# A change to a kernel

A Trainium2 kernel in raw Bass. Each change is traced through the code before it is run; then its result is given, and at the end why.

## The inputs

From the reference program:

~~~python
D_MODEL = 1024
BATCH = 1
SEQ = 512
DEPTH = 4
N_MIXERS = 3
SB_HEAD_DIM = 128
SB_HEADS = D_MODEL // SB_HEAD_DIM
DIFF_HALF_DIM = 128
DIFF_HEADS = D_MODEL // (2 * DIFF_HALF_DIM)
MEM_HEAD_DIM = 64
MEM_HEADS = 4
MEM_LEN = 256
MEM_WIDTH = MEM_HEADS * MEM_HEAD_DIM
MIX_WIDTH = D_MODEL
IN_WIDTH = 3 * MIX_WIDTH + MEM_WIDTH
OUT_IN_WIDTH = MIX_WIDTH + MEM_WIDTH
CONV_WIDTH = 3
D_FF = -(-8 * D_MODEL // (3 * 256)) * 256
BLOCK_Q = 128
N_DIFF = (DEPTH + 1) // 3
N_CONV = DEPTH // 3
NORM_EPS = 1e-6
HEAD_NORM_EPS = 1e-5
LAMBDA_STD = 0.1
DEPTH_2 = 1
D_A = D_MODEL
SGU_CHUNK = 128
SGU_GROUPS = 8
RWKV_HEAD = 64
D_B = D_MODEL
N_HEADS_B = D_B // RWKV_HEAD
LORA_W = _lora_dim(1.8, 0.5)
LORA_A = _lora_dim(1.8, 0.5)
LORA_G = _lora_dim(0.6, 0.8)
C_B = 3 * D_B + LORA_W + LORA_A + LORA_G
P_TOTAL = 2 * D_A + C_B + 2 * D_MODEL
D_FF_2 = 4 * D_MODEL
LN_EPS = 1e-5
GN_EPS = 64e-5
_first_inputs = second_inputs
_narrow_inputs = second_inputs
def setup_inputs(seed=0):
    out = dict(first_inputs(seed))
    for name, value in second_inputs(seed + 1).items():
        if name != "x":
            out[name + "_2"] = value
    return out
def setup_inputs(seed=0):
    import zlib
    import numpy as np
    out = dict(_drawn_inputs(seed))
    spreads = {}
    factors = {}
    for name, (base, spread) in spreads.items():
        noise = np.random.default_rng([zlib.crc32(name.encode()), seed]).standard_normal(out[name].shape)
        drawn = base * np.exp(spread * noise) if base else spread * noise
        out[name] = __import__('jax').numpy.asarray(drawn.astype(out[name].dtype))
    for name, factor in factors.items():
        out[name] = (out[name] * factor).astype(out[name].dtype)
    return out
~~~

## The kernel

This version passes the check below. Parts that the changes do not touch are left out, as marked.

~~~python
import math
from contextlib import ExitStack
import numpy as np
import concourse.bass as bass
from concourse import mybir
F32 = mybir.dt.float32
F32R = mybir.dt.float32r
ALU = mybir.AluOpType
ACT = mybir.ActivationFunctionType
AX = mybir.AxisListType
S_ = 512
D = 1024
# ... lines 13 to 19 left out
C_GATE = 2048 + 3360
# ... lines 21 to 52 left out
class Tally:
    def __init__(self, handle):
        self.handle, self.n, self.value, self.counted = handle, 0, {}, False
    def up(self, *keys, by=1):
        self.n += by
        for k in keys:
            self.value[k] = self.n
        return self.handle, by
    def at(self, key):
        return self.handle, self.value[key] if self.counted else 0
    def now(self):
        return self.handle, self.n
class Nothing:
    def then_inc(self, sem, by):
        return self
class Engine:
    def __init__(self, e):
        self.e, self.passed, self.table = e, {}, None
    def wait_ge(self, sem, value):
        if self.e is not None and self.passed.get(id(sem), 0) < value:
            self.passed[id(sem)] = value
            self.e.wait_ge(sem, value)
    def mm(self, out, l, r, start, stop, skip=False):
        return self.e.matmul(out, l, r, start=start, stop=stop, skip_group_check=skip) if self.e else Nothing()
    def tp(self, out, in_, ident):
        return self.e.transpose(out, in_, ident) if self.e else Nothing()
    def act(self, out, in_, func, scale=1.0, bias=0.0, accum=None):
        if not self.e:
            return Nothing()
        table = TABLES.get(func)
        if table and table != self.table:
            self.table = table
            if table == EXPSET:
                self.e.preload_act_table_set(EXPSET)
        if func == ACT.Copy:
            return self.e.activation(out, in_, func, scale=scale)
        return self.e.activation(out, in_, func, bias=bias, scale=scale, accum_out=accum)
    def tt(self, out, a, b, op):
        return self.e.tensor_tensor(out, a, b, op) if self.e else Nothing()
# ... lines 92 to 97 left out
    def cp(self, out, in_):
        return self.e.tensor_copy(out, in_) if self.e else Nothing()
# ... lines 100 to 119 left out
class Job:
    def __init__(self, name, W, l, c0, ncols, parts, post, width=256, form="T", ntok=4, norm=None, bank=None, needs=(), gives=(), arg=None, lat=0.0,
                 later=(), dve=0.69):
        self.name, self.W, self.l, self.c0, self.ncols, self.post = name, W, l, c0, ncols, post
        self.parts = []
        for k0, kc, src, a0 in parts:
            j = -(-kc // -(-kc // (USZ // width)))
            self.parts += [(k0 + x, min(j, kc - x), src, a0 + x) for x in range(0, kc, j)]
        self.width, self.form, self.ntok, self.norm, self.bank, self.needs, self.gives, self.arg = (
            width, form, ntok, norm, bank, tuple(needs), tuple(gives), arg)
        self.lat, self.later, self.dve = lat, tuple(later), dve
class Step:
    def __init__(self, name, *args, pe=0.0, lat=0.0, far=3.0, act=0.0, dve=0.0, pool=0.0, wait=0.15, gap=0.1, hold=False, needs=(),
                 gives=(), group=None, last=False):
        self.name, self.args, self.pe, self.lat, self.far, self.needs, self.gives = name, args, pe, lat, far, tuple(needs), tuple(gives)
        self.parts, self.wait, self.gap, self.hold = (act, dve, pool), wait, gap, hold
        self.group, self.last = group, last
def job_steps(job, grain=2):
    out = []
    for cg in range(job.c0, job.c0 + job.ncols, job.width):
        tiles = job.width // 128 if job.form == "T" else job.ntok
# ... lines 141 to 143 left out
        for pi, (k0, kc, src, a0) in enumerate(job.parts):
            for mi in range(tiles):
                for ka in range(0, kc, grain):
                    kb = min(ka + grain, kc)
                    last = mi == tiles - 1 and kb == kc
                    end = last and pi == len(job.parts) - 1
                    out.append(Step("mm", job, cg, pi, mi, ka, kb, pe=cols * (kb - ka), group=(job.name, cg, pi), last=last,
                                    needs=job.needs if cg == job.c0 and pi == 0 else job.later if pi else (),
                                    lat=job.lat if end else 0.0, act=tiles / 2 * 1.75 if end and job.form == "N" else 1.05 if mi == 0 and ka == 0 and grain > 1 else 0.0,
                                    dve=1.25 if mi == 0 and ka == 0 and not end else job.dve * tiles if end and job.form == "T" else 0.0,
                                    gives=job.gives if end and cg + job.width >= job.c0 + job.ncols else ()))
# ... lines 155 to 161 left out
def arrange(*chains, even=0):
    t, free, given, at, ready, holder, out = 0.0, [0.0] * 3, {}, [0] * len(chains), [0.0] * len(chains), None, []
    left = [sum(s.pe + s.lat for s in c) for c in chains]
    while any(i < len(c) for i, c in zip(at, chains)):
# ... lines 166 to 180 left out
        end = begin + s.pe
# ... lines 182 to 199 left out
def stick_steps(l, heads, u):
    out = []
    for h in heads:
        out += [Step("stick_scores", l, h, u, pe=2.2, far=0.0, needs=[("qkv", l, h // 2)] + ([("head", l, h - 2)] if h > 1 else []),
                     gives=[("scored", l, h)])]
        for b in range(3):
            out += [Step("stick_log", l, h, u, b, far=0.0, act=(1.9, 1.9, 1.25)[b], gives=[("ln", l, h, b)])]
        for b in range(3):
            out += [Step("stick_plus", l, h, u, b, far=0.0, wait=0.0, dve=(0.7, 0.7, 0.42)[b], pool=(0.3, 0.55, 0.3)[b], needs=[("ln", l, h, b)],
                         gives=[("log", l, h, b)])]
        for b in range(3):
            out += [Step("stick_high", l, h, u, b, far=0.0, wait=0.0, act=(0.6, 0.6, 0.35)[b], needs=[("log", l, h, b)], gives=[("high", l, h, b)])]
        for b in range(3):
            out += [Step("stick_low", l, h, u, b, far=0.0, wait=0.0, dve=(0.69, 0.69, 0.42)[b], needs=[("high", l, h, b)],
                         gives=[("split", l, h, b)])]
        out += [Step("stick_sums", l, h, u, pe=2.6, far=0.0, act=1.4, pool=1.0, needs=[("split", l, h, b) for b in range(3)],
                     gives=[("exp", l, h)]),
                Step("stick_values", l, h, u, pe=2.2, far=0.0, act=0.6, dve=0.69, needs=[("exp", l, h)] + ([("mem", l)] if h >= 4 else []),
                     gives=[("head", l, h)])]
    return out
def diff_steps(l, heads, u):
    out = []
    for h in heads:
        def scores(q):
            w = 0.27 * (q + 1)
            return [Step("diff_scores", l, h, q, 0, u, pe=0.22 * (q + 1), dve=w + 0.4, needs=[("qkv", l, h)] if q == 3 else []),
                    Step("diff_scores", l, h, q, 1, u, pe=0.22 * (q + 1), far=0.0, dve=w + 0.4, gap=0.6 + 0.11 * (q + 1),
                         gives=[("exp", l, h, q)] + ([("scored", l, h)] if q == 0 else []))]
# ... lines 228 to 234 left out
def mem_steps(l):
    out = []
    for n in range(4):
        out += [Step("mem_scores", l, n, pe=0.9, far=0.0, dve=1.6, gap=3.2, gives=[("mem_exp", l, n)], needs=[("mq", l)] if n == 0 else []),
                Step("mem_probs", l, n, far=0.0, wait=0.0, dve=1.8, needs=[("mem_exp", l, n)], gives=[("mem_probs", l, n)]),
# ... lines 240 to 244 left out
def out_jobs(l):
    W = ("w_o", l)
# ... lines 247 to 254 left out
def qkv_jobs(l):
    W, jobs = ("w_in", l), []
# ... lines 257 to 268 left out
def conv_jobs(l):
    W, jobs = ("w_in", l), []
    a = [(0, KT, "a", 0)]
    jobs.append(Job(("mq", l), W, l, 3 * D, 256, a, "mq", norm=2 * l, gives=[("mq", l)]))
    for g in range(4):
        jobs.append(Job(("cc", l, g), W, l, D + 256 * g, 256, a, "conv_c", norm=2 * l, arg=g))
        jobs.append(Job(("ch", l, g), W, l, 2 * D + 256 * g, 256, a, "conv_h", norm=2 * l, arg=g))
        jobs.append(Job(("cb", l, g), W, l, 256 * g, 256, a, "conv_b", norm=2 * l, arg=g, needs=[("mem", l)] if g >= 2 else [],
                        gives=[("head", l, 2 * g), ("head", l, 2 * g + 1)]))
    return jobs
def ffn_jobs(l, W1, W2, chunks, up0, gate, up, last, norm):
    jobs, c, end = [], 0, sum(chunks[-1])
    a = [(0, KT, "a", 0)]
    for f0, n in chunks:
        while c < min(f0 + n + 2, end):
            if gate:
                jobs.append(Job((gate, l, c), W1, l, 128 * c, 256, a, gate, norm=norm, arg=c))
            jobs.append(Job((up, l, c), W1, l, up0 + 128 * c, 256, a, up, norm=norm, arg=c))
# ... lines 287 to 293 left out
        done = f0 + n == end
        jobs.append(Job(("down", l, f0), W2, l, 0, D, parts, last if done else "add", norm=norm + 1))
    return jobs
def pair_steps(p, u):
    a = [(0, KT, "a", 0)]
    def proj(name, j, b):
        steps = job_steps(Job((name, p), ("w_in_2", 0), "r", C_RWKV + 1024 * j + 128 * p, 128, a, "shift", width=128, norm=9,
                              bank=[3 * u + b], arg=(name, j, p, u), dve=2.0), 1)
        steps[-1].far, steps[-1].gives = 0.0, (("shift", name, p),)
        return steps
    def vec(name, *args, **more):
        return Step(name, p, u, *args, far=0.0, **more)
    out = [Step("rw_begin", p, u)]
    out += proj("k", 1, 1)
    out += [vec("rw_lora", pe=2.6, dve=1.75, wait=1.9), vec("rw_unit", dve=0.5, gap=0.8, gives=[("kk2", p)])]
    out += proj("v", 2, 2)
    out += [Step("rw_square", p, u, pe=0.9, needs=[("kk2", p)]), vec("rw_norm", dve=0.68, gap=2.6, gives=[("inverse", p)])]
    out += proj("r", 0, 1)
    out += [Step("rw_turn_v", p, u, pe=0.45, needs=[("shift", "v", p)]),
            vec("rw_key", dve=2.0, needs=[("inverse", p)], gives=[("key", p)]),
            vec("rw_bonus", dve=1.45, needs=[("shift", "r", p), ("key", p)], gives=[("rk", p)]),
# ... lines 315 to 327 stand in the diff
        out += [vec("rw_step_a", ck, pe=0.25, dve=0.29, hold=True), vec("rw_step_b", ck, pe=0.6, dve=0.29, wait=-0.25, hold=True,
                                                                        lat=0.0 if ck < 7 else 1.2)]
    out += [vec("rw_out", pe=0.9, dve=0.75, gap=0.8, hold=True), Step("rw_var", p, u, pe=0.9, lat=1.6),
            vec("rw_end", dve=2.3, gives=[("end", p)])]
    return out
# ... lines 333 to 341 stand in the diff
def the_order():
    stages = []
    def stage(ring, *chains, even=0):
        stages.append((ring, arrange(*chains, even=even)))
    order_mem = [Step("load_mem")]
    for l in range(DEPTH):
        W = ("w_mem_kv", l)
        order_mem += job_steps(Job(("memk", l), W, l, 0, 256, [(0, KT, "mem", 0)], "memk", norm="mem", arg=l))
        order_mem += job_steps(Job(("memv", l), W, l, 256, 256, [(0, KT, "mem", 0)], "memv", form="N", ntok=2, norm="mem", arg=l))
        order_mem += [Step("mem_store", l)]
    load = [Step("begin", lat=12.0)] + [Step("load_x", k, pe=0.45, lat=1.5) for k in range(KT + 1)]
    stage([0, 1, 2, 3], load, order_mem[:9] + [Step("mem_norm")] + order_mem[9:13] + [Step("mem_lambda")] + order_mem[13:])
    stage([0], [Step("mem_first")])
    for l in range(DEPTH):
        norm = [Step("norm", 2 * l, pe=2.5, lat=4.0)]
# ... lines 357 to 364 left out
        both = arrange(*sides, main[:8] + norm + main[8:])
# ... lines 366 to 378 left out
    side += [Step("rw_store", p, far=0.0, dve=0.62, wait=0.7, hold=p == 7, needs=[("end", p)], gives=[("o", p)]) for p in range(8)]
# ... lines 380 to 388 left out
    held = jobs_steps(held_jobs(), 1)
# ... lines 390 to 399 left out
    order, plan, unit, bank = [], [], {}, {}
# ... lines 401 to 416 left out
            tile = (job.name, cg, mi if job.form == "T" else mi // 2)
# ... lines 418 to 423 left out
            order.append(("mm", job, cg, pi, mi, ka, kb, unit[key], bank[tile]))
# ... lines 425 to 448 left out
        self.product, self.turned, self.meansq, self.attended = t("product"), t("turned"), t("meansq"), t("attended")
        self.rw_product = [t(f"rw_product{u}") for u in range(2)]
        self.weight_hi, self.norm_hi, self.square, self.rstd = t("weight_hi"), t("norm_hi"), t("square"), t("rstd")
        self.act_evict, self.act_attn, self.act_value, self.act_turn = t("act_evict"), t("act_attn"), t("act_value"), t("act_turn")
        self.rw_act = [t(f"rw_act{u}") for u in range(2)]
        self.weight_lo, self.norm_lo, self.evict, self.operand_lo = t("weight_lo"), t("norm_lo"), t("evict"), t("operand_lo")
        self.dve_attn, self.dve_value = t("dve_attn"), t("dve_value")
        self.rw_dve = [t(f"rw_dve{u}") for u in range(2)]
# ... lines 457 to 460 left out
class Kernel:
    def __init__(self, d, m, P, sems, order, plan):
        self.d, self.m, self.P, self.S, self.order, self.plan = d, m, P, sems, order, plan
        self.c, self.v, self.st = m["c"], m["v"], m["st"]
        self.ident = m["c"][:, K_IDENT:K_IDENT + 128]
    def bank(self, b):
        return self.P[:, b, :]
    def const(self, k, n=128):
        return self.c[:, k:k + n]
    def vec(self, j, p):
        return self.v[:, 128 + 8 * j + p:129 + 8 * j + p]
# ... lines 472 to 485 left out
    def weights(self, u):
        W, k0, kc, c0, w = self.plan[u]
        s, n = u % NSLOT, kc * w
        return [self.m[x][s][:, 0:n].rearrange("p (k n) -> p k n", n=w) for x in ("hi", "lo")]
def tensor_program(e, K):
    m, P, S, c = K.m, K.P, K.S, K.c
    ident, bank = K.ident, K.bank
    freed = {}
    def take(*banks):
        for b in banks:
            if b in freed:
                tally, key = freed[b]
                e.wait_ge(*tally.at(key))
# ... lines 499 to 526 left out
    def mm(job, cg, pi, mi, ka, kb, u, b):
        hi, lo = K.weights(u)
        k0, kc, src, a0 = job.parts[pi]
        H, L = K.operand(src)
        last_part = pi == len(job.parts) - 1
        if pi == 0 and ka == 0 and (job.form == "T" or mi % 2 == 0):
            take(b)
        e.wait_ge(*S.weight_lo.at(u))
        signals = []
        if kb == kc and mi == (job.width // 128 if job.form == "T" else job.ntok) - 1:
            signals.append(("unit", u))
        for k in range(ka, kb):
            if src == "a":
                e.wait_ge(*S.norm_lo.at((job.norm, k0 + k)))
            elif src == "mem":
                e.wait_ge(*S.norm_lo.at(("mem", k0 + k)))
            elif src == "mix" or src == "mo":
                e.wait_ge(*S.dve_value.at((job.l, k0 + k)))
            else:
                e.wait_ge(*S.operand_lo.at((src, job.l, k0 + k)))
            first, last = pi == 0 and k == 0, last_part and k == kc - 1
            if job.form == "T":
                n = H.shape[-1]
                o = bank(b)[:, 0:n]
                wh, wl = hi[:, k, 128 * mi:128 * mi + 128], lo[:, k, 128 * mi:128 * mi + 128]
                e.mm(o, wl, H[:, a0 + k, :], first, False)
                e.mm(o, wh, L[:, a0 + k, :], False, False)
                t = e.mm(o, wh, H[:, a0 + k, :], False, last)
            else:
                o = bank(b)[:, 256 * (mi % 2):256 * (mi % 2) + 256]
                ah, al = H[:, a0 + k, 128 * mi:128 * mi + 128], L[:, a0 + k, 128 * mi:128 * mi + 128]
                e.mm(o, ah, lo[:, k, :], first and mi % 2 == 0, False, True)
                e.mm(o, al, hi[:, k, :], False, False, True)
                t = e.mm(o, ah, hi[:, k, :], False, last, True)
        if last_part and kb == kc and (job.form == "T" or mi % 2):
            tile = mi if job.form == "T" else mi // 2
            signals.append((job.name, cg, tile))
            freed[b] = (S.act_evict if job.form == "N" else S.evict, (job.name, cg, tile))
        if signals:
            t.then_inc(*S.product.up(*signals))
# ... lines 567 to 653 left out
        B, A, g = 2 + 3 * u, m["sA"][u], h // 2
# ... lines 655 to 696 left out
    def rw_free(u, j, tally, key):
        freed[3 * u + j] = (tally, key)
# ... lines 699 to 712 left out
    def rw_square(p, u):
        e.wait_ge(*S.rw_act[u].at((p, "kk2")))
        take(3 * u)
        e.mm(bank(3 * u), K.const(K_BONES), m["rw"][u]["S0"], True, True).then_inc(*S.rw_product[u].up((p, "kk2")))
# ... lines 717 to 726 left out
    def rw_decay(p, u):
# ... lines 728 to 731 left out
    def rw_turn(p, u, n):
        A = m["rw"][u]
# ... lines 734 to 748 left out
        for j in range(2):
            rw_free(u, j, S.rw_act[u], (p, "nat", 0))
    def rw_gram(p, u, n):
        A, js = m["rw"][u], ((2, 1), (0, 2))[n]
        src = (A["aa"], A["S2"])[n]
        e.wait_ge(*S.rw_dve[u].at((p, "kd")))
        for j in js:
            take(3 * u + j)
# ... lines 757 to 762 left out
        for h in range(2):
            rw_free(u, js[h], S.rw_dve[u], (p, "gram", n, h))
    def rw_first(p, u):
        A = m["rw"][u]
        take(3 * u, 3 * u + 1)
# ... lines 768 to 771 left out
                t = e.mm(o, A["KR"][rows, 0, 64 * ck:64 * ck + 64], A["aa"][rows, 64 * ck:64 * ck + 64], True, True, True)
        t.then_inc(*S.rw_product[u].up((p, "first")))
        rw_free(u, 0, S.rw_dve[u], (p, "first"))
        rw_free(u, 1, S.rw_dve[u], (p, "first"))
    def half(h, x):
        return slice(64 * (h ^ x), 64 * (h ^ x) + 64)
    def plain(a):
# ... lines 779 to 784 stand in the diff
                for x in range(2):
                    s, t = (h ^ x, x) if back else (x, h ^ x)
                    i = e.mm(P[64 * t:64 * t + 64, 3 * u + s, 64 * q:64 * q + 64], l(h, q, s), r(h, q, s), True, True, True)
        return i
    def rw_level_a(p, u, n):
        A = m["rw"][u]
# ... lines 791 to 827 stand in the diff
        return m["rw"][u]["nat"][:, n, :].rearrange("p (q f) -> p q f", f=128)
    def rw_init(p, u):
        A, vN = m["rw"][u], natural(u, 3)
        e.wait_ge(*S.rw_act[u].at((p, "nat", 2)))
        take(3 * u, 3 * u + 1)
        across(u, lambda h, q, s: A["LG"][64 * s:64 * s + 64, 1, h, q, 0:64],
               lambda h, q, s: vN[64 * s:64 * s + 64, q, 64 * h:64 * h + 64], False).then_inc(*S.rw_product[u].up((p, "U", 6)))
# ... lines 835 to 841 stand in the diff
            for h in range(2):
                for x in range(2):
                    t = e.mm(P[64 * h:64 * h + 64, 3 * u + 1 + x, 64 * q:64 * q + 64], kN(h, q, h ^ x), Z(h, q, h ^ x),
                             True, True, True)
        t.then_inc(*S.rw_product[u].up((p, "WT")))
# ... lines 847 to 853 stand in the diff
        rw_free(u, 0, S.rw_act[u], (p, "Ut"))
        rw_free(u, 1, S.rw_act[u], (p, "Ut"))
    def rw_step_a(p, u, ck):
        A, x, q = m["rw"][u], ck % 2, ck // 2
        rows, cs = slice(64 * x, 64 * x + 64), slice(64 * ck, 64 * ck + 64)
        hs = [slice(64 * h, 64 * h + 64) for h in range(2)]
        e.wait_ge(*S.rw_dve[u].at((p, "S", ck)))
        e.wait_ge(*S.rw_dve[u].at((p, "WT", 1)))
        e.wait_ge(*S.rw_act[u].at((p, "Ut")))
        take(3 * u + 1, 3 * u + 2)
        for h in range(2):
            e.mm(P[rows, 3 * u + 1 + h, 256:320], A["lwd"][hs[h], cs], A["St"][hs[h], :], True, True, True)
        for hr in hs:
            t = e.mm(P[hr, 3 * u + 1 + x, 64 * q:64 * q + 64], A["St"][hr, :], A["KR"][hr, 1, cs], True, False, True)
        t.then_inc(*S.rw_product[u].up((p, "Y", ck)))
    def rw_step_b(p, u, ck):
        A, x, q = m["rw"][u], ck % 2, ck // 2
# ... lines 871 to 897 left out
    def sgu_turn():
        e.wait_ge(*S.sgu_w_in.at(0))
        for b in range(2):
            take(4 + b)
            for i in range(4):
                t = e.tp(P[:, 4 + b, 128 * i:128 * i + 128], m["wsn"][:, 4 * b + i, :], ident)
            t.then_inc(*S.turned.up(("ws", b)))
            freed[4 + b] = (S.evict, ("ws", b))
    def sgu_mix(g):
# ... lines 907 to 909 left out
        take(b)
# ... lines 911 to 916 left out
    def finish():
        for k in range(KT):
            b = k % 4
            e.wait_ge(*S.evict.at(("y", k)))
            take(b)
            for q in range(4):
                t = e.tp(P[:, b, 128 * q:128 * q + 128], m["x"][:, k, 128 * q:128 * q + 128], ident)
            t.then_inc(*S.turned.up(("y", k)))
            freed[b] = (S.act_evict, ("y", k))
    todo = dict(load_mem=load_mem, load_x=load_x, norm=norm, mem_norm=mem_norm, mem_lambda=mem_lambda, mem_scores=mem_scores,
# ... lines 927 to 933 stand in the diff
        if name in todo:
            todo[name](*args)
def scalar_program(e, K):
    m, P, S, c, v, st = K.m, K.P, K.S, K.c, K.v, K.st
    bank = K.bank
    eps = lambda j: c[:, K_EPS + j:K_EPS + j + 1]
    def split_high(u):
# ... lines 941 to 946 left out
        e.act(m["hi"][s][:, 0:n], m["raw"][s][:, 0:n], ACT.Copy).then_inc(*S.weight_hi.up(u))
    def norm_tile(n, k):
        gc, x = GAIN[n], m["x"][:, k, :]
        def high():
            e.wait_ge(*S.evict.at(("x", n, k)))
            e.act(m["aH"][:, k, :], x, ACT.Copy, v[:, gc + k:gc + k + 1]).then_inc(*S.norm_hi.up((n, k)))
# ... lines 953 to 963 left out
    def load_mem():
# ... lines 965 to 985 left out
        for k in range(KT):
            o = P[:, (1 + k) % 8, 0:256]
            e.wait_ge(*S.turned.at(("mem", k)))
            e.act(m["memH"][:, k, :], o, ACT.Copy, v[:, 88 + k:89 + k]).then_inc(*S.norm_hi.up(("mem", k)))
# ... lines 990 to 995 left out
    def rsqrt2(key, R, o, rc, oc):
        e.wait_ge(*S.meansq.at(key))
        e.act(R, o, ACT.Ln, 1.0, eps(0)).then_inc(*S.rstd.up())
        first = S.rstd.now()
        e.act(rc, oc, ACT.Ln, 1.0, eps(0)).then_inc(*S.rstd.up((key, "read")))
        second = S.rstd.now()
        e.wait_ge(*first)
# ... lines 1003 to 1007 left out
    def mem_norm():
        e.wait_ge(*S.const_in.at(0))
        e.act(m["cR"][:, :], c[:, K_NTRI:K_NTRI + 256], ACT.Copy).then_inc(*S.act_evict.up("signs"))
# ... lines 1011 to 1016 left out
        mt = (cg - (0 if job.post in ("add", "x") else job.c0)) // 128 + tile
# ... lines 1018 to 1124 left out
        B, A = 2 + 3 * u, m["sA"][u]
# ... lines 1126 to 1128 left out
    def stick_values(l, h, u):
# ... lines 1130 to 1132 left out
        e.act(m["mixH"][:, h, :], bank(2 + 3 * u), ACT.Copy).then_inc(*S.act_value.up((l, h)))
# ... lines 1134 to 1138 left out
    def diff_turn(l, h, q, u):
# ... lines 1140 to 1143 left out
        e.act(m["dT"][u][:, 0:q + 1, 128 * q:128 * q + 128], P[:, 4 + 3 * u, 0:w].rearrange("p (j n) -> p j n", n=128),
              ACT.Copy).then_inc(*S.act_attn.up(("turned", l, h, q)))
    def diff_values(l, h, u):
        ds, dT = m["ds"][u], m["dT"][u]
        for f in range(2):
            e.wait_ge(*S.attended.at(("values", l, h, f)))
            e.act(ds[:, f, :], bank(2 + 3 * u + f), ACT.Copy).then_inc(*S.act_attn.up(("mixed", l, h, f)))
# ... lines 1151 to 1154 left out
    def diff_mean(l, h, u):
# ... lines 1156 to 1158 left out
        e.wait_ge(*S.act_attn.now())
        e.act(rs, rs, ACT.Exp, -0.5).then_inc(*S.act_attn.up(("inverse", l, h)))
        for f in range(2):
# ... lines 1162 to 1164 left out
            e.act(m["mixH"][:, 2 * h + f, :], ds_row(u, f), ACT.Copy).then_inc(*S.act_value.up((l, 2 * h + f)))
# ... lines 1166 to 1170 left out
    def rw_lora(p, u):
        A, done, mine = m["rw"][u], S.rw_product[u], S.rw_act[u]
        e.wait_ge(*done.at((p, "lora_w")))
        e.act(A["lwd"], bank(3 * u + 1), ACT.Sigmoid, 1.0, K.vec(1, p)).then_inc(*mine.up((p, "lwd")))
        e.wait_ge(*done.at((p, "lora_a")))
        e.act(A["aa"], bank(3 * u + 2), ACT.Sigmoid, 1.0, K.vec(2, p)).then_inc(*mine.up((p, "aa")))
        e.wait_ge(*done.at((p, "lora_g")))
        e.act(A["g"], bank(3 * u), ACT.Copy).then_inc(*mine.up((p, "g")))
    def rw_unit(p, u):
        A = m["rw"][u]
        e.wait_ge(*S.rw_dve[u].at((p, "kk")))
        e.act(A["S0"], A["kk"], ACT.Square).then_inc(*S.rw_act[u].up((p, "kk2")))
    def rw_norm(p, u):
        A, mine = m["rw"][u], S.rw_act[u]
        e.wait_ge(*S.rw_dve[u].at((p, "kk_norm")))
        e.act(A["S1"], A["S1"], ACT.Ln, 2.0 ** 20, eps(3)).then_inc(*mine.up())
        e.wait_ge(*mine.now())
        e.act(A["S1"], A["S1"], ACT.Exp, -0.5, eps(4)).then_inc(*mine.up((p, "kk_inv")))
    def rw_turn_v(p, u):
        e.wait_ge(*S.rw_product[u].at((p, "turn_v")))
        e.act(m["rw"][u]["nat"][:, 3, :], bank(3 * u + 2), ACT.Copy).then_inc(*S.rw_act[u].up((p, "nat3")))
    def rw_bonus(p, u):
        A, mine = m["rw"][u], S.rw_act[u]
        e.wait_ge(*S.rw_dve[u].at((p, "before")))
        e.act(A["S0"], A["S0"], ACT.Exp).then_inc(*mine.up((p, "e0")))
        e.wait_ge(*S.rw_dve[u].at((p, "k")))
        e.act(A["S1"], A["cs"], ACT.Exp).then_inc(*mine.up((p, "e1")))
    def rw_decay(p, u):
        A, mine = m["rw"][u], S.rw_act[u]
        e.wait_ge(*S.rw_dve[u].at((p, "bonus")))
        e.act(A["S2"], A["cs"], ACT.Exp, -1.0).then_inc(*mine.up((p, "e2")))
    def rw_turn(p, u, n):
        e.wait_ge(*S.rw_product[u].at((p, "turn", n)))
        out = m["rw"][u]["nat"][:, n, :]
        if n:
            e.act(out, bank(3 * u + (2, 0)[n - 1]), ACT.Copy).then_inc(*S.rw_act[u].up((p, "nat", n)))
        else:
            e.act(two(out), P[:, 3 * u:3 * u + 2, 0:256], ACT.Copy).then_inc(*S.rw_act[u].up((p, "nat", n)))
# ... lines 1209 to 1224 stand in the diff
    def rw_start(p, u):
        A, mine = m["rw"][u], S.rw_act[u]
        e.wait_ge(*S.rw_product[u].at((p, "Ut")))
        e.act(two(A["cs"]), P[:, 3 * u:3 * u + 2, 0:256], ACT.Copy).then_inc(*mine.up((p, "Ut")))
        e.wait_ge(*S.rw_dve[u].at((p, "S", 0)))
        e.act(A["SD"][:, :], A["St"][:, :], ACT.Copy, A["dc"][:, 0:1]).then_inc(*mine.up((p, "SD", 0)))
    def rw_step_b(p, u, ck):
        A = m["rw"][u]
        if ck < 7:
            e.wait_ge(*S.rw_dve[u].at((p, "S", ck + 1)))
            e.act(A["SD"][:, :], A["St"][:, :], ACT.Copy, A["dc"][:, ck + 1:ck + 2]).then_inc(*S.rw_act[u].up((p, "SD", ck + 1)))
    def even(x, n):
        return x.rearrange("p (q x f) -> p q x f", x=2, f=64)[:, :, n, :]
    def rw_out(p, u):
        A, mine = m["rw"][u], S.rw_act[u]
        e.wait_ge(*S.rw_dve[u].at((p, "S", 8)))
        e.wait_ge(*S.rw_product[u].at((p, "O", 7)))
        e.act(even(A["r"], 0), P[:, 3 * u + 1, 0:256].rearrange("p (q f) -> p q f", f=64), ACT.Copy).then_inc(*mine.up((p, "O0")))
        e.wait_ge(*S.rw_dve[u].at((p, "centred")))
        e.act(A["k"], A["r"], ACT.Square).then_inc(*mine.up((p, "squared")))
    def rw_var(p, u):
        A, mine = m["rw"][u], S.rw_act[u]
        e.wait_ge(*S.rw_product[u].at((p, "var")))
        e.act(A["k"], bank(3 * u), ACT.Ln, 1.0 / 64, eps(2)).then_inc(*mine.up((p, "var_read")))
        e.wait_ge(*mine.now())
        e.act(A["k"], A["k"], ACT.Exp, -0.5).then_inc(*mine.up((p, "inv")))
    def rw_store(p):
# ... lines 1252 to 1255 left out
        e.act(m["bH"][:, p, :], m["o"][:, p, :], ACT.Copy).then_inc(*S.act_turn.up(("rw", p)))
# ... lines 1257 to 1259 left out
    def load_u(g):
        e.wait_ge(*S.held_in[g % 2].at(g))
        e.act(m["hold"][g % 2], m["hold"][g % 2], ACT.Gelu).then_inc(*S.act_turn.up(("u", g)))
# ... lines 1263 to 1265 left out
    def sgu_mix(g):
        e.wait_ge(*S.evict.at(("sgu_s", g)))
        e.act(m["aH"][:, g, :], (m["acc"], m["sq"])[g % 2][:, :], ACT.Copy).then_inc(*S.act_turn.up(("sgu", g)))
# ... lines 1269 to 1275 left out
    def sgu_inverse():
# ... lines 1277 to 1279 left out
        e.wait_ge(*S.act_turn.now())
        e.act(a[:, :, 2], a[:, :, 2], ACT.Exp, -0.5).then_inc(*S.act_turn.up("ln"))
    def finish():
        for k in range(KT):
            e.wait_ge(*S.turned.at(("y", k)))
            e.act(m["y"][:, :, 128 * k:128 * k + 128], bank(k % 4).rearrange("p (q n) -> p q n", q=4), ACT.Copy
                  ).then_inc(*S.act_evict.up(("y", k)))
    todo = dict(load_mem=load_mem, load_x=load_x, norm=norm, mem_norm=mem_norm, mem_lambda=mem_lambda, mem_scores=mem_scores, mem_turn=mem_turn,
# ... lines 1288 to 1290 left out
                rw_level_a=rw_level_a, rw_init=rw_init, rw_start=rw_start, rw_step_b=rw_step_b, rw_out=rw_out, rw_var=rw_var,
# ... lines 1292 to 1296 left out
def vector_program(e, K):
    m, P, S, c, v, st = K.m, K.P, K.S, K.c, K.v, K.st
    bank = K.bank
# ... lines 1300 to 1345 left out
        mt = (cg - (0 if job.post in ("add", "x") else job.c0)) // 128 + tile
# ... lines 1347 to 1529 left out
    def rw_lora(p, u):
        A, mine = m["rw"][u], S.rw_dve[u]
        e.wait_ge(*S.rw_act[u].at((p, "lwd")))
        e.ts(A["lwd"], A["lwd"], -math.exp(-0.5), None, ALU.mult).then_inc(*mine.up())
        e.wait_ge(*mine.now())
        e.wait_ge(*S.scan_in.at(0))
        e.scan(A["cs"], c[:, K_SCAN:K_SCAN + 512], A["lwd"]).then_inc(*mine.up((p, "cs")))
    def rw_unit(p, u):
        A, mine = m["rw"][u], S.rw_dve[u]
        e.wait_ge(*mine.at((p, "shifted", "k")))
        e.ts(A["kk"], A["k"], K.vec(3, p), None, ALU.mult).then_inc(*mine.up((p, "kk")))
    def rw_norm(p, u):
        A, mine = m["rw"][u], S.rw_dve[u]
        e.wait_ge(*S.rw_product[u].at((p, "kk2")))
        e.ts(A["S1"], bank(3 * u), 1e-24, None, ALU.max).then_inc(*mine.up((p, "kk_norm")))
    def rw_key(p, u):
        A, mine = m["rw"][u], S.rw_dve[u]
        e.wait_ge(*S.rw_act[u].at((p, "kk_inv")))
        e.tt(A["kk"], A["kk"], A["S1"], ALU.mult).then_inc(*mine.up((p, "unit")))
        e.wait_ge(*S.rw_act[u].at((p, "aa")))
        e.wait_ge(*mine.now())
        e.ts(A["S1"], A["aa"], 1.0, K.vec(4, p), ALU.subtract, ALU.mult).then_inc(*mine.up())
        e.wait_ge(*mine.now())
        e.stt(A["k"], A["S1"], 1.0, A["k"], ALU.add, ALU.mult).then_inc(*mine.up((p, "k")))
    def rw_bonus(p, u):
        A, mine = m["rw"][u], S.rw_dve[u]
        e.wait_ge(*mine.at((p, "shifted", "r")))
        e.wait_ge(*mine.at((p, "k")))
        e.stt(A["S2"], A["r"], K.vec(5, p), A["k"], ALU.mult, ALU.mult).then_inc(*mine.up((p, "rk")))
        e.wait_ge(*mine.at((p, "cs")))
        e.tt(A["S0"], A["cs"], A["lwd"], ALU.subtract).then_inc(*mine.up((p, "before")))
    def rw_decay(p, u):
        A, mine = m["rw"][u], S.rw_dve[u]
# ... lines 1563 to 1566 left out
        e.tt(A["KR"][:, 0, :], A["kk"], A["S0"], ALU.mult).then_inc(*mine.up((p, "KR0")))
    def rw_scale(p, u, n):
        A, mine = m["rw"][u], S.rw_dve[u]
        chunks = A["S1"].rearrange("p (n t) -> p n t", t=64)
# ... lines 1571 to 1574 left out
        e.tt(A["KR"][:, 1, :], A["r"], A["S1"], ALU.mult)
        e.cp(A["dc"], chunks[:, :, 63])
        e.stt(A["aa"], A["kk"], -1.0, A["aa"], ALU.mult, ALU.mult).then_inc(*mine.up())
        e.wait_ge(*mine.now())
        e.wait_ge(*S.rw_act[u].at((p, "e2")))
        e.tt(A["aa"], A["aa"], A["S2"], ALU.mult).then_inc(*mine.up((p, "nb")))
    def rw_gram(p, u, n):
        mask = c[:, K_LH:K_LH + 128].unsqueeze(1).to_broadcast([128, 4, 128])
        e.wait_ge(*S.rw_product[u].at((p, "gram", n)))
        for h in range(2):
            e.tt(m["rw"][u]["LG"][:, n, h], bank(3 * u + ((2, 1), (0, 2))[n][h]).rearrange("p (q f) -> p q f", f=128), mask,
                 ALU.mult).then_inc(*S.rw_dve[u].up((p, "gram", n, h)))
    def q8(x):
# ... lines 1588 to 1614 stand in the diff
            if n == 1:
                e.wait_ge(*S.rw_act[u].at((p, "e2")))
            else:
                e.wait_ge(*S.rw_product[u].at((p, "U", n - 1)))
            level_mask(u, (A["cs"], A["S1"])[(n + 1) % 2], n + 1).then_inc(*S.rw_dve[u].up((p, "X", n + 1)))
# ... lines 1620 to 1626 stand in the diff
        e.tt(Z, Z, bank(3 * u + 2), ALU.add).then_inc(*S.rw_dve[u].up((p, "Z", n)))
    def parity(x, n):
        return x.rearrange("p (q x f) -> p q x f", x=2, f=64)[:, :, n, :]
    def rw_solve(p, u):
        A, mine = m["rw"][u], S.rw_dve[u]
        e.wait_ge(*S.rw_product[u].at((p, "WT")))
        for x in range(2):
            e.cp(parity(A["lwd"], x), q8(P[:, 3 * u + 1 + x, 0:256])).then_inc(*mine.up((p, "WT", x)))
        e.memset(A["St"][:, :], 0.0).then_inc(*mine.up((p, "S", 0)))
    def rw_step_a(p, u, ck):
        A, q, rows = m["rw"][u], ck // 2, slice(64 * (ck % 2), 64 * (ck % 2) + 64)
        e.wait_ge(*S.rw_product[u].at((p, "Y", ck)))
        e.tt(A["Y"][rows, :].rearrange("p (h f) -> p h f", h=2), P[rows, 3 * u + 1:3 * u + 3, 256:320],
             A["cs"].rearrange("p (h q f) -> p h q f", h=2, f=64)[rows, ::1 - 2 * (ck % 2), q, :], ALU.add).then_inc(*S.rw_dve[u].up((p, "Y", ck)))
    def rw_step_b(p, u, ck):
        A = m["rw"][u]
        e.wait_ge(*S.rw_act[u].at((p, "SD", ck)))
        e.wait_ge(*S.rw_product[u].at((p, "S", ck)))
        e.stt(A["St"][:, :], P[:, 3 * u + 2 - ck % 2, 320:384], A["dc"][:, ck:ck + 1], A["SD"][:, :], ALU.mult, ALU.add
              ).then_inc(*S.rw_dve[u].up((p, "S", ck + 1)))
    def rw_out(p, u):
        A, mine = m["rw"][u], S.rw_dve[u]
        e.wait_ge(*S.rw_product[u].at((p, "O", 7)))
        e.cp(parity(A["r"], 1), q8(P[:, 3 * u + 2, 0:256])).then_inc(*mine.up((p, "O1")))
        e.wait_ge(*S.rw_product[u].at((p, "mean")))
        e.stt(A["r"], bank(3 * u), -1.0 / 64, A["r"], ALU.mult, ALU.add).then_inc(*mine.up((p, "centred")))
    def rw_end(p, u):
        A, mine = m["rw"][u], S.rw_dve[u]
        e.wait_ge(*S.rw_act[u].at((p, "inv")))
        e.stt(A["r"], A["r"], K.vec(6, p), A["k"], ALU.mult, ALU.mult).then_inc(*mine.up())
        e.wait_ge(*mine.now())
        e.stt(A["r"], A["r"], K.vec(7, p), A["v"], ALU.add, ALU.add).then_inc(*mine.up())
        e.wait_ge(*mine.now())
# ... lines 1660 to 1666 left out
    def sgu_turn():
        up = c[:, K_UP:K_UP + 128].unsqueeze(1).to_broadcast([128, 4, 128])
        for b in range(2):
            e.wait_ge(*S.turned.at(("ws", b)))
            e.tt(m["wsT"][:, 4 * b:4 * b + 4, :], bank(4 + b).rearrange("p (g i) -> p g i", g=4), up, ALU.mult
                 ).then_inc(*S.evict.up(("ws", b)))
    def sgu_stats(q):
# ... lines 1674 to 1678 left out
        e.wait_ge(*S.evict.now())
        e.aggr(ag, bs).then_inc(*S.evict.up(("aggr", q)))
    def sgu_norm(q, j):
# ... lines 1682 to 1686 left out
        e.wait_ge(*S.evict.now())
        e.stt(y, y, rs, m["lnb"][:, n], ALU.mult, ALU.add).then_inc(*S.evict.up(("ln", q, j)))
    def sgu_mix(g):
# ... lines 1690 to 1694 left out
        e.tt(ss, bank(4 + g % 2), m["hold"][g % 2], ALU.mult).then_inc(*S.evict.up(("sgu_s", g)))
# ... lines 1696 to 1702 left out
             ).then_inc(*S.operand_lo.up(("sgu", "s", g)))
    def finish():
        e.wait_ge(*S.rstd.at(11))
        for k in range(KT):
            x = m["x"][:, k, :]
            e.wait_ge(*S.evict.at(written[k]))
            e.stt(x, x, v[:, 200 + k:201 + k], m["R"][:, :], ALU.mult, ALU.mult).then_inc(*S.evict.up(("y", k)))
# ... lines 1710 to 1716 stand in the diff
    for name, *args in K.order:
        if name in todo:
            todo[name](*args)
def pool_program(e, K):
    m, S = K.m, K.S
    R = m["R"][:, :]
    def square_sum(n, k, acc, sq):
# ... lines 1724 to 1726 left out
        e.tt(acc, acc, sq, ALU.add).then_inc(*S.square_sum.up((n, k)))
# ... lines 1728 to 1737 left out
    def evict(job, cg, tile, b):
        key, post = (job.name, cg, tile), job.post
        mt = (cg - (0 if job.post in ("add", "x") else job.c0)) // 128 + tile
# ... lines 1741 to 1755 left out
        b, A = FLAT[n][0], m["sA"][u]
# ... lines 1757 to 1761 left out
        A = m["sA"][u]
# ... lines 1763 to 1770 left out
def sync_program(e, K):
    m, d, S = K.m, K.d, K.S
    def fetch(u):
        if u < len(K.plan):
            W, k0, kc, c0, w = K.plan[u]
# ... lines 1776 to 1901 left out
    def at(name, shape, dt=F32, off=None):
        n = 4 * int(np.prod(shape))
        o = pos[0] if off is None else off
        if off is None:
            pos[0] += (n + 63) // 64 * 64
        m[name] = nc.alloc_sbuf_tensor_at(name, [128] + list(shape), dt, offset=o)
        return o
# ... lines 1909 to 1965 left out
        at(n, sh, off=r[0])
# ... lines 1967 to 1975 left out
        rw = {n: m[f"{n}{u}"] for n in ("LG", "nat")}
# ... lines 1977 to 1995 left out
def second_order_program(nc, d):
    m = memory_map(nc)
    order, plan = the_order()
    with ExitStack() as ctx:
        psum = ctx.enter_context(nc.psum_tensor("P", [128, 8, 512], F32))
        S = Semaphores(lambda name: ctx.enter_context(nc.semaphore(name)))
        K = Kernel(d, m, psum, S, order, plan)
# ... lines 2003 to 2025 left out
def kernel(**inputs):
# ... lines 2027 to 2039 left out
    d["held"] = nc.dram_tensor("held_dram", (24, 128, S_), F32, kind="Internal").ap()
# ... lines 2041 to 2045 left out
~~~

## The check

Each version is built for the chip and then run in the instruction-level simulator with its race detector on. The run must end, and the outputs must be finite and agree with the reference within bounds. A version can fail by a data race, a semaphore race, a deadlock, NaN or inf, wrong values, a read of memory that it has not written, or a refusal by the build. The simulator fills memory that was never written with NaN and refuses most reads of bytes that still belong to an earlier tile.

## Change 1, to the kernel above

~~~diff
--- before.py
+++ after.py
@@ -315,13 +315,13 @@
             vec("rw_decay", pe=0.9, dve=1.4, hold=True, needs=[("rk", p)]), vec("rw_turn", 0, pe=0.6),
             vec("rw_scale", 0, dve=2.4, hold=True), vec("rw_turn", 1, pe=0.45), vec("rw_scale", 1, dve=0.7, hold=True),
             vec("rw_turn", 2, pe=0.45, lat=0.7), vec("rw_gram", 0, pe=0.9, dve=1.4), vec("rw_gram", 1, pe=0.9, dve=1.4, gap=-0.6, hold=True),
-            vec("rw_first", pe=0.6, dve=2.3, hold=True)]
+            vec("rw_first", pe=0.6, dve=2.3, gap=-0.85, hold=True)]
     for n in range(1, 6):
-        out += [vec("rw_level_a", n, pe=0.5 if n > 1 else 1.2, lat=0.85, dve=1.7 if n == 1 else 0.84 if n < 5 else 0.0,
-                    needs=[("T", p, n - 1)] if n > 1 else [])]
+        out += [vec("rw_level_a", n, pe=0.45, dve=0.84 if n < 5 else 0.0, needs=[("T", p, n - 1)] if n > 1 else []),
+                vec("rw_level_z", n - 1, pe=0.45, lat=0.5, dve=0.69, gives=[("Z", p, n - 1)])]
         if n < 5:
-            out += [vec("rw_level_b", n, pe=0.5, dve=0.7, needs=[("Z", p, n - 1)] if n > 1 else [], gives=[("T", p, n)])]
-        out += [vec("rw_level_c", n, pe=0.9, dve=0.7, needs=[("Z", p, n - 1)] if n > 1 else [], gives=[("Z", p, n)])]
+            out += [vec("rw_level_b", n, pe=0.45, dve=0.7, needs=[("Z", p, n - 1)], gives=[("T", p, n)])]
+    out += [vec("rw_level_c", 5, pe=0.9, dve=0.7, needs=[("Z", p, 4)], gives=[("Z", p, 5)])]
     out += [Step("rw_init", p, u, pe=0.5), vec("rw_solve", pe=0.5, dve=0.85, gap=-0.4, hold=True, needs=[("Z", p, 5)]),
             Step("rw_start", p, u, pe=0.5, lat=0.9)]
     for ck in range(8):
@@ -333,9 +333,9 @@
 def held_jobs():
     W, a = ("w_in_2", 0), [(0, KT, "a", 0)]
     return [Job("held_v", W, "s", D, D, a, "held_v", form="N", norm=9, arg=0),
-            Job("held_u", W, "s", 0, D, a, "held", norm=9, arg=8),
-            Job("held_b", W, "s", C_GATE + D, D, a, "held", norm=9, arg=16),
-            Job("held_a", W, "s", C_GATE, D, a, "held", norm=9, arg=24, gives=[("held",)])]
+            Job("held_u", W, "s", 0, D, a, "held", needs=[("end", 0)], norm=9, arg=8),
+            Job("held_b", W, "s", C_GATE + D, D, a, "held", needs=[("end", 2)], norm=9, arg=16),
+            Job("held_a", W, "s", C_GATE, D, a, "held", needs=[("end", 4)], norm=9, arg=24, gives=[("held",)])]
 def mix_jobs(name, Wp, src, needs, later):
     return [Job((name, "mix", mp), (Wp, 0), "s", 256 * mp, 256, [(0, KT, src, 0)], "mix_" + name, norm=9, arg=mp,
                 needs=needs, later=later, bank=[6, 7] if mp % 2 == 0 else [0, 1]) for mp in range(4)]
@@ -779,6 +779,8 @@
         return lambda h, q, s: a[64 * s:64 * s + 64, 256 * h + 64 * q:256 * h + 64 * q + 64]
     def paired(a):
         return lambda h, q, s: a[64 * s:64 * s + 64, 256 * (h ^ s) + 64 * q:256 * (h ^ s) + 64 * q + 64]
+    def turned(a):
+        return lambda h, q, s: a[64 * s:64 * s + 64, 128 * q + 64 * (h ^ s):128 * q + 64 * (h ^ s) + 64]
     def across(u, l, r, back):
         for q in range(4):
             for h in range(2):
@@ -791,37 +793,34 @@
         e.wait_ge(*S.rw_dve[u].at((p, "X", n)))
         e.wait_ge(*S.rw_dve[u].at((p, "T", n - 1)))
         take(3 * u, 3 * u + 1)
-        across(u, plain((A["cs"], A["S1"])[n % 2]), paired(A["k"]), False).then_inc(*S.rw_product[u].up((p, "U", n)))
+        across(u, plain((A["cs"], A["S1"])[n % 2]), turned(A["k"]), False).then_inc(*S.rw_product[u].up((p, "U", n)))
         rw_free(u, 0, S.rw_act[u], (p, "U", n))
         rw_free(u, 1, S.rw_act[u], (p, "U", n))
-        if n == 1:
-            take(3 * u + 2)
-            for q in range(4):
-                for x in range(2):
-                    t = e.mm(P[half(1, x), 3 * u + 2, 64 * q:64 * q + 64], paired(A["k"])(1, q, x), ident[half(0, x), half(0, x)],
-                             True, True, True)
-            t.then_inc(*S.rw_product[u].up((p, "Z0")))
-            rw_free(u, 2, S.rw_act[u], (p, "Z0"))
+    def rw_level_z(p, u, n):
+        A = m["rw"][u]
+        e.wait_ge(*S.rw_dve[u].at((p, "T", n)))
+        take(3 * u + 2)
+        for q in range(4):
+            t = e.tp(P[:, 3 * u + 2, 128 * q:128 * q + 128], A["k"][:, 128 * q:128 * q + 128], ident)
+        t.then_inc(*S.rw_product[u].up((p, "Z", n)))
+        rw_free(u, 2, S.rw_dve[u], (p, "Z", n))
     def rw_level_b(p, u, n):
         A = m["rw"][u]
         e.wait_ge(*S.rw_act[u].at((p, "U", n)))
         e.wait_ge(*S.rw_dve[u].at((p, "Z", n - 1)))
-        e.wait_ge(*S.rw_act[u].at((p, "Z0")))
         take(3 * u, 3 * u + 1)
-        across(u, plain(A["kk"]), paired(A["S0"]), True).then_inc(*S.rw_product[u].up((p, "dT", n)))
+        across(u, turned(A["kk"]), paired(A["S0"]), True).then_inc(*S.rw_product[u].up((p, "dT", n)))
         rw_free(u, 0, S.rw_dve[u], (p, "T", n))
         rw_free(u, 1, S.rw_dve[u], (p, "T", n))
     def rw_level_c(p, u, n):
         A = m["rw"][u]
         e.wait_ge(*S.rw_act[u].at((p, "U", n)))
         e.wait_ge(*S.rw_dve[u].at((p, "Z", n - 1)))
-        e.wait_ge(*S.rw_act[u].at((p, "Z0")))
         take(3 * u + 2)
         for q in range(4):
             for h in range(2):
                 for s in range(2):
-                    t = e.mm(P[64 * s:64 * s + 64, 3 * u + 2, 256 * h + 64 * q:256 * h + 64 * q + 64], paired(A["S0"])(h, q, s),
-                             plain(A["kk"])(h, q, s), True, True, True)
+                    t = e.mm(turned(P[:, 3 * u + 2, :])(h, q, s), paired(A["S0"])(h, q, s), turned(A["kk"])(h, q, s), True, True, True)
         t.then_inc(*S.rw_product[u].up((p, "dZ", n)))
         rw_free(u, 2, S.rw_dve[u], (p, "Z", n))
     def natural(u, n):
@@ -835,7 +834,7 @@
         rw_free(u, 0, S.rw_act[u], (p, "U", 6))
         rw_free(u, 1, S.rw_act[u], (p, "U", 6))
     def rw_solve(p, u):
-        kN, Z = plain(m["rw"][u]["nat"][:, 0, :]), plain(m["rw"][u]["kk"])
+        kN, Z = plain(m["rw"][u]["nat"][:, 0, :]), turned(m["rw"][u]["kk"])
         e.wait_ge(*S.rw_dve[u].at((p, "Z", 5)))
         take(3 * u + 1, 3 * u + 2)
         for q in range(4):
@@ -847,7 +846,7 @@
         rw_free(u, 1, S.rw_dve[u], (p, "WT", 0))
         rw_free(u, 2, S.rw_dve[u], (p, "WT", 1))
     def rw_start(p, u):
-        A, Z = m["rw"][u], plain(m["rw"][u]["kk"])
+        A, Z = m["rw"][u], turned(m["rw"][u]["kk"])
         e.wait_ge(*S.rw_act[u].at((p, "U", 6)))
         take(3 * u, 3 * u + 1)
         across(u, Z, paired(A["S0"]), True).then_inc(*S.rw_product[u].up((p, "Ut")))
@@ -927,7 +926,7 @@
                 mem_turn=mem_turn, mem_values=mem_values, stick_scores=stick_scores, stick_sums=stick_sums, stick_values=stick_values,
                 diff_scores=diff_scores, diff_turn=diff_turn, diff_values=diff_values, diff_mean=diff_mean,
                 rw_lora=rw_lora, rw_square=rw_square, rw_turn_v=rw_turn_v, rw_decay=rw_decay, rw_turn=rw_turn, rw_gram=rw_gram,
-                rw_first=rw_first, rw_level_a=rw_level_a, rw_level_b=rw_level_b, rw_level_c=rw_level_c, rw_init=rw_init,
+                rw_first=rw_first, rw_level_a=rw_level_a, rw_level_z=rw_level_z, rw_level_b=rw_level_b, rw_level_c=rw_level_c, rw_init=rw_init,
                 rw_solve=rw_solve, rw_start=rw_start, rw_step_a=rw_step_a, rw_step_b=rw_step_b, rw_out=rw_out, rw_var=rw_var, sgu_turn=sgu_turn,
                 sgu_mix=sgu_mix, finish=finish, mm=mm)
     for name, *args in K.order:
@@ -1209,16 +1208,13 @@
     def two(x):
         return x.rearrange("p (b f) -> p b f", b=2)
     def rw_level_a(p, u, n):
+        out = two(m["rw"][u]["S0"])
         e.wait_ge(*S.rw_product[u].at((p, "U", n)))
         if n > 1:
-            e.wait_ge(*S.rw_product[u].at((p, "dZ", n - 1)))
+            e.wait_ge(*S.rw_product[u].at((p, "dT", n - 1)))
         else:
             e.wait_ge(*S.rw_dve[u].at((p, "KR0")))
-        A = m["rw"][u]
-        e.act(two(A["S0"]), P[:, 3 * u:3 * u + 2, 0:256], ACT.Copy).then_inc(*S.rw_act[u].up((p, "U", n)))
-        if n == 1:
-            e.wait_ge(*S.rw_product[u].at((p, "Z0")))
-            e.act(A["kk"][:, 256:512], P[:, 3 * u + 2, 0:256], ACT.Copy).then_inc(*S.rw_act[u].up((p, "Z0")))
+        e.act(out, P[:, 3 * u:3 * u + 2, 0:256], ACT.Copy).then_inc(*S.rw_act[u].up((p, "U", n)))
     def rw_init(p, u):
         e.wait_ge(*S.rw_product[u].at((p, "U", 6)))
         e.act(two(m["rw"][u]["S0"]), P[:, 3 * u:3 * u + 2, 0:256], ACT.Copy).then_inc(*S.rw_act[u].up((p, "U", 6)))
@@ -1588,27 +1584,27 @@
         return x.rearrange("p (q f) -> p q f", f=64)
     def half(x, h):
         return x.rearrange("p (h q f) -> p h q f", h=2, f=64)[:, h]
-    def two(x):
-        return x.rearrange("p (b f) -> p b f", b=2)
+    def blocks(x):
+        return x.rearrange("p (q b f) -> p b q f", b=2, f=64)
     def eye(n):
         return c[:, K_EYE:K_EYE + 64].unsqueeze(1).to_broadcast([128, n, 64])
-    def level_mask(u, out, n, heads=2):
+    def level_mask(u, out, n):
         mask = c[:, K_LEV + 64 * n:K_LEV + 64 * n + 64].unsqueeze(1).to_broadcast([128, 4, 64])
-        for h in range(heads):
+        for h in range(2):
             t = e.tt(half(out, h), m["rw"][u]["LG"][:, 0, h, :, 0:64], mask, ALU.mult)
         return t
     def rw_first(p, u):
         A, mine = m["rw"][u], S.rw_dve[u]
         low = c[:, K_LOW:K_LOW + 64].unsqueeze(1).unsqueeze(1).to_broadcast([128, 2, 4, 64])
         e.wait_ge(*S.rw_product[u].at((p, "first")))
-        e.tt(A["k"].rearrange("p (b q f) -> p b q f", b=2, f=64), P[:, 3 * u:3 * u + 2, 0:256].rearrange("p b (q f) -> p b q f", f=64),
+        e.tt(blocks(A["k"]), P[:, 3 * u:3 * u + 2, 0:256].rearrange("p b (q f) -> p b q f", f=64),
              low, ALU.mult).then_inc(*mine.up((p, "first")))
         e.wait_ge(*mine.now())
         e.tt(q8(A["k"]), q8(A["k"]), eye(8), ALU.add).then_inc(*mine.up((p, "T", 0)))
         level_mask(u, A["S1"], 1).then_inc(*mine.up((p, "X", 1)))
-        level_mask(u, A["kk"], 0, 1).then_inc(*mine.up())
-        e.wait_ge(*mine.now())
-        e.tt(half(A["kk"], 0), half(A["kk"], 0), eye(4), ALU.add).then_inc(*mine.up((p, "Z", 0)))
+    def rw_level_z(p, u, n):
+        e.wait_ge(*S.rw_product[u].at((p, "Z", n)))
+        e.cp(m["rw"][u]["kk"], bank(3 * u + 2)).then_inc(*S.rw_dve[u].up((p, "Z", n)))
     def rw_level_a(p, u, n):
         A = m["rw"][u]
         if n < 5:
@@ -1620,7 +1616,7 @@
     def rw_level_b(p, u, n):
         T = m["rw"][u]["k"]
         e.wait_ge(*S.rw_product[u].at((p, "dT", n)))
-        e.tt(two(T), two(T), P[:, 3 * u:3 * u + 2, 0:256], ALU.add).then_inc(*S.rw_dve[u].up((p, "T", n)))
+        e.tt(blocks(T), blocks(T), P[:, 3 * u:3 * u + 2, 0:256].rearrange("p b (q f) -> p b q f", f=64), ALU.add).then_inc(*S.rw_dve[u].up((p, "T", n)))
     def rw_level_c(p, u, n):
         Z = m["rw"][u]["kk"]
         e.wait_ge(*S.rw_product[u].at((p, "dZ", n)))
@@ -1710,7 +1706,7 @@
     todo = dict(load_mem=load_mem, load_x=load_x, mem_norm=mem_norm, mem_lambda=mem_lambda, mem_scores=mem_scores, mem_probs=mem_probs,
                 mem_values=mem_values, stick_plus=stick_plus, stick_low=stick_low, stick_values=stick_values, diff_scores=diff_scores,
                 diff_probs=diff_probs, diff_mean=diff_mean, first_end=first_end, rw_lora=rw_lora, rw_unit=rw_unit,
-                rw_norm=rw_norm, rw_key=rw_key, rw_bonus=rw_bonus, rw_decay=rw_decay, rw_scale=rw_scale, rw_gram=rw_gram, rw_first=rw_first, rw_level_a=rw_level_a,
+                rw_norm=rw_norm, rw_key=rw_key, rw_bonus=rw_bonus, rw_decay=rw_decay, rw_scale=rw_scale, rw_gram=rw_gram, rw_first=rw_first, rw_level_a=rw_level_a, rw_level_z=rw_level_z,
                 rw_level_b=rw_level_b, rw_level_c=rw_level_c, rw_solve=rw_solve, rw_step_a=rw_step_a, rw_step_b=rw_step_b,
                 rw_out=rw_out, rw_end=rw_end, rw_store=rw_store, sgu_turn=sgu_turn, sgu_stats=sgu_stats,
                 sgu_norm=sgu_norm, sgu_mix=sgu_mix, finish=finish, split_low=split_low, evict=evict)
~~~

### Trace

1. Hunks in order.
- `pair_steps`: adds `rw_level_z` for n = 0..4, keeps `rw_level_b` for 1..4 and `rw_level_c` only for 5; new costs and gap.
- `held_jobs`: three jobs gain `needs` on `("end", 0/2/4)`.
- Tensor: adds `turned(a)` (column `128*q + 64*(h^s)`). `rw_level_a` reads `A["k"]` through it and loses the Z0 part. New `rw_level_z` transposes `k` into bank 3u+2. `rw_level_b`, `rw_level_c`, `rw_solve` and `rw_start` read `kk` through it, and waits on rw_act "Z0" go.
- Scalar `rw_level_a`: waits dT n-1 instead of dZ n-1; Z0 copy removed.
- Vector: `two` becomes `blocks`; `rw_first` loses its kk writes; `rw_level_z` copies bank 3u+2 to kk; `rw_level_b` adds through `blocks`. Both `todo` tables gain the name.

2. Layout of T in `k`. `across(..., back=False)` puts its result at partition half t = h^s in bank s, so b = h^t. `back=True` has s = h^x, t = x, bank s = h^t. Both give block b = h^(partition half). The old column was 256b+64q; `blocks` with "(q b f) -> p b q f" gives 128q+64b. `turned` reads half s at 128q+64(h^s), the same place. Example h=1, q=3, s=0: column 384+64 = 448, partitions 0..63; `rw_first` writes b=1, q=3 there. `eye(8)` goes on all eight 64-blocks, which does not depend on their order. Shapes [128,2,4,64] agree for output, PSUM input and `low`.

3. Does the transpose yield the Z which the readers expect? Block `k[:,128q:128q+128]` at half s', block b holds T(h = b^s', chunk s'). After the transpose it lies at half b = h^s', column block s' = h^b. That is `turned(kk)(h,q,b)`. The old head-0 and head-1 Z sat at half h^chunk, column 256h; only the column changes. In `rw_level_b`, l and r both start at half s = h^x, with S0 there holding U of chunk x, and the output goes to half x. So dT = Z^T U = T U, as before.

4. `rw_level_c(5)`: output `turned(P[:, 3u+2, :])(h,q,s)`, lhsT `paired(S0)` at half s, rhs `turned(kk)` at half s. Vector then does `Z + bank` element for element, and output and kk have the same columns. For h=1, q=0, s=1: output partitions 64..127, columns 0..63, with kk the same. Each (h,q,s) has its own block: at s=0 column 64h, at s=1 column 64(1-h). No overlap, and nothing accumulates onto a neighbour. Row half and column half are both s, so the two row tiles write disjoint quadrants of the bank.

5. `rw_solve`: `Z(h,q,h^x)` reads half h^x, column 128q+64x, where chunk x sits. `kN` is on the same half. `rw_start` passes Z to `across` with back=True, the same as level_b. Both are right.

6. Legality of the transpose: [128,128] into 128 fp32 columns, four to one 2 KiB bank. `finish` and `sgu_turn` use the same form. The Trainium skill's PSUM page says a first_mm clears bits, not data, so four complete transposes keep their data. `k` has all 512 columns written by `rw_first` before T0. The vector copy reads one full bank, with one PSUM input.

7. Z trips, n=0: PE waits T0 and takes bank 3u+2, last freed by rw_dve (p,"gram",1,1), since js for n=1 is (0,2). It signals product "Z",0; vector copies to kk and signals "Z",0. Could an older reader of kk still run? Vector's KR0 and aa reads precede its T0 increment, which PE waits for before the transposes whose product value vector waits for, and PE reads precede that product value. PE matmuls complete in program order, as the TensorE page says, so that closes.

8. Trip n=2: PE level_a 2 waits X2 and T1, and takes banks 0,1 freed by dve T1. level_z 1 waits T1, takes bank 2 freed by dve Z0, and transposes. Does the vector overwrite of kk meet `rw_level_b(1)`, which reads it? It waits product "Z",1, issued after dT1 on the same tally. level_b 2 waits act U2 and dve Z1, then reads kk and S0. Then vector T2 rewrites k after dT2, which is behind both readers of k (U2, Z1).

9. Last trip: level_a 5, level_z 4, no level_b, level_c 5. U5 goes to S0 after `dT 4`, the only remaining reader of U4, because level_c(4) is gone; dropping the dZ wait is therefore sound. level_c waits U5 and Z4. On the vector queue `tt(Z, Z, bank)` follows the Z4 copy by way of dZ5, whose PE issue waited Z4. Key "Z",5 comes only from level_c, so no key is recorded twice. `rw_init` rewrites S0 after product U6, later than dZ5.

10. First-trip S0 write: branch n=1 still waits `KR0`. X(n+1) waits product U n-1, the reader of that parity's buffer; for n=1 it waits `e2`, the read of cs. Both are unchanged. Does anything still wait on a removed key? act "Z0" and product "Z0" vanish together with the waits in level_b and level_c. Product "dZ",n for n<5 has no printed waiter left.

11. Deadlock? Each program walks one order. Every wait in level_z names T n-1 (earlier step), its own product, or the earlier bank release. `arrange` needs: ("Z",p,n-1) is given by level_z before level_b; ("Z",p,4) before level_c; ("T",p,4) by level_b(4). The scalar program has no level_z and needs none.

12. Held needs: `("end",p)` is given by `rw_end`. Could a pair up to 4 need ("held",)? The `pair_steps` lines show no such need. The lines that combine the chains are left out. The `rw_store` steps with `needs=[("end", p)]` are built beside them, which suggests those keys exist in that stage, though it does not prove it. Held jobs' banks are not printed, but `take` waits for the last release of a bank recorded in `freed`, and weight units are numbered by walking the order.

13. Names: `two` is removed from vector_program. The printed users there were only `rw_level_b`; scalar's own `two` stays. Hidden vector lines might use it, which cannot be settled here. `turned` and `blocks` do not shadow printed names; `S.turned` is an attribute. `half` in vector is still used by `level_mask`.

14. Weighing: layout algebra, waits and bank releases all agree, and no printed line fails. The riskiest new access is vector's kk overwrite against PE's read in level_b; `e.wait_ge(*S.rw_product[u].at((p, "Z", n)))` closes it. What remains is the hidden stage assembly for the held needs. The forecast is a pass.

Verdict before the run: it passes the check (chance of passing: 88 in 100).

### Result

The version passed the check. It also gave the right result on a Trainium2 chip.

## Why change 1 passed

A near version failed with a data race:

~~~text
PsumBankConflict: PSUM bank conflict (core 0): Activation READ(P) and the earlier PE WRITE(P) both use PSUM bank 0, partitions 0-31, and nothing orders them: the earlier instruction is PE instruction #12262 and engine Activation is only synchronized with PE instructions through #12249.
Prior Instruction I-15224 :  PE Matmult out=[dt.float32@P_set+448:[[4096, 64], [1, 64]]] in=[dt.float32@c_66_set:[[2565, 64], [1, 64]], dt.float32@rw_k0_114_set+192:[[512, 64], [1, 64]]] start_tensor_calc=True stop_tensor_calc=True tile_size=(64, 64) tile_position=(0, 0) 
[cut]
~~~

From that version to this one (the hunks that bear on the fault; 10 others are left out):

~~~diff
--- before.py
+++ after.py
@@ -780,10 +780,12 @@
     def paired(a):
         return lambda h, q, s: a[64 * s:64 * s + 64, 256 * (h ^ s) + 64 * q:256 * (h ^ s) + 64 * q + 64]
-    def across(u, l, r, back, c0=0):
+    def turned(a):
+        return lambda h, q, s: a[64 * s:64 * s + 64, 128 * q + 64 * (h ^ s):128 * q + 64 * (h ^ s) + 64]
+    def across(u, l, r, back):
         for q in range(4):
             for h in range(2):
                 for x in range(2):
                     s, t = (h ^ x, x) if back else (x, h ^ x)
-                    i = e.mm(P[64 * t:64 * t + 64, 3 * u + s, c0 + 64 * q:c0 + 64 * q + 64], l(h, q, s), r(h, q, s), True, True, True)
+                    i = e.mm(P[64 * t:64 * t + 64, 3 * u + s, 64 * q:64 * q + 64], l(h, q, s), r(h, q, s), True, True, True)
         return i
     def rw_level_a(p, u, n):
@@ -798,9 +800,9 @@
         A = m["rw"][u]
         e.wait_ge(*S.rw_dve[u].at((p, "T", n)))
-        if n:
-            e.wait_ge(*S.rw_dve[u].at((p, "Z", n - 1)))
-        else:
-            e.wait_ge(*S.rw_dve[u].at((p, "first")))
-        across(u, paired(A["k"]), lambda h, q, s: ident[half(0, s), half(0, s)], False, 256).then_inc(*S.rw_product[u].up((p, "Z", n)))
+        take(3 * u + 2)
+        for q in range(4):
+            t = e.tp(P[:, 3 * u + 2, 128 * q:128 * q + 128], A["k"][:, 128 * q:128 * q + 128], ident)
+        t.then_inc(*S.rw_product[u].up((p, "Z", n)))
+        rw_free(u, 2, S.rw_dve[u], (p, "Z", n))
     def rw_level_b(p, u, n):
         A = m["rw"][u]
@@ -1214,7 +1215,5 @@
         else:
             e.wait_ge(*S.rw_dve[u].at((p, "KR0")))
-        for j in range(2):
-            t = e.act(out[:, j], P[:, 3 * u + j, 0:256], ACT.Copy)
-        t.then_inc(*S.rw_act[u].up((p, "U", n)))
+        e.act(out, P[:, 3 * u:3 * u + 2, 0:256], ACT.Copy).then_inc(*S.rw_act[u].up((p, "U", n)))
     def rw_init(p, u):
         e.wait_ge(*S.rw_product[u].at((p, "U", 6)))
@@ -1605,9 +1604,6 @@
         level_mask(u, A["S1"], 1).then_inc(*mine.up((p, "X", 1)))
     def rw_level_z(p, u, n):
-        Z = two(m["rw"][u]["kk"])
         e.wait_ge(*S.rw_product[u].at((p, "Z", n)))
-        for j in range(2):
-            t = e.cp(Z[:, j], P[:, 3 * u + j, 256:512])
-        t.then_inc(*S.rw_dve[u].up((p, "Z", n)))
+        e.cp(m["rw"][u]["kk"], bank(3 * u + 2)).then_inc(*S.rw_dve[u].up((p, "Z", n)))
     def rw_level_a(p, u, n):
         A = m["rw"][u]
~~~

`rw_level_z` follows `rw_level_a` on PE, just as Activation drains banks 3u and 3u+1 into `S0`. The transposes take no part in that: they write `P[:, 3 * u + 2, ...]` after `take(3 * u + 2)`, and `rw_free(u, 2, S.rw_dve[u], (p, "Z", n))` guards the bank's next user.

The near version instead sent Z through `across(..., False, 256)` into columns 256 to 511 of banks 3u and 3u+1. It had no `take`, only waits on `rw_dve`. The message's write fits: `P_set+448` is 256 + 64·3 in bank 0, and its operands are `c` (the identity) and `rw_k0` at 192, so u=0, q=3, h=0, x=0. That is the 13th matmul of the Z `across`; 12249 + 13 = 12262 if the numbering is consecutive, 12249 being the last U matmul. The reader is likely Activation's copy of columns 0 to 255 for `(p, "U", n)`; the cut message does not name it, nor n.

The rule, from the message and the Trainium skill's PSUM page, goes by bank and quadrant: disjoint columns do not help. The rewrite of `kk` is separately ordered by product `(p, "Z", n)`, issued after the previous `dT`.

The trace in hindsight. The forecast was right. Steps 7 and 8 decided it: they put the transposes in bank 3u+2, behind its vector release, and order each rewrite of `kk` after the preceding `dT`. Steps 2 to 5 recount correctly.

A gap remains: the trace never sets the new PE writes against Activation's pending read of banks 3u and 3u+1, the near version's fault, and step 14 ranks the `kk` overwrite first.

Steps 12 and 13 rested on left-out lines: stage assembly for `("end", 0)`, `("end", 2)`, `("end", 4)`, and possible hidden users of vector's `two`. The pass settles both for this build: no deadlock, no missing name. The chip run gave the right result.

To carry over. When a PE write is added between a PSUM result and its evacuation by another engine, check the bank and quadrant it touches rather than its columns, and find the `take` or wait that covers that reader.
